# A change to a kernel

A Trainium2 kernel in raw Bass. Each change is traced through the code before it is run; then its result is given, and at the end why.

## The inputs

From the reference program:

~~~python
D_MODEL = 1024
BATCH = 1
SEQ = 128
DEPTH = 2
DEC_BATCH = 1
DEC_SEQ = 256
PAST_LEN = 128
GRID_W = 64
BLOCK_Q = 128
N_HEADS = 8
N_KV_HEADS = 2
HEAD_DIM = 64
Q_PER_KV = N_HEADS // N_KV_HEADS
ATTN_W = N_HEADS * HEAD_DIM
KV_W = N_KV_HEADS * HEAD_DIM
N_FREQ = HEAD_DIM // 4
ROPE_THETA = 10000.0
CHUNK = 128
SGU_GROUPS = 4
SGU_W = 512
SGU_GW = SGU_W // SGU_GROUPS
R_HEADS = 8
R_HEAD = 64
RW = R_HEADS * R_HEAD
LORA_W = 64
LORA_A = 64
LORA_G = 128
CONV_W = 3
DECAY_SCALE = 0.606531
GN_EPS = 64e-5
N_BRANCH = 3
N_EXPERTS = 64
TOP_K = 6
D_EXPERT = 128
D_SHARED = 256
ROUTED_SCALE = 2.5
EPS = 1e-6
IN_SIZES = (ATTN_W, KV_W, KV_W, SGU_W, SGU_W, 3 * RW, 2 * LORA_W, 2 * LORA_A, LORA_G, N_BRANCH * D_MODEL)
N_IN = ATTN_W + 2 * KV_W + 2 * SGU_W + 3 * RW + 2 * LORA_W + 2 * LORA_A + LORA_G + N_BRANCH * D_MODEL
kernel_name = 'hybrid_dit_prefix_ctx_step'
~~~

The reference program's inputs, by name, type and shape:

~~~text
x_prompt: float32 [1, 128, 1024]
x_sample: float32 [1, 256, 1024]
cache_k: float32 [1, 2, 128, 2, 64]
cache_v: float32 [1, 2, 128, 2, 64]
state_wkv: float32 [1, 2, 2, 8, 64, 64]
c: float32 [1, 1024]
c_ctx: float32 [1024]
mod_w: float32 [2, 1024, 6144]
mod_b: float32 [2, 6144]
norm1_g: float32 [2, 1024]
norm2_g: float32 [2, 1024]
w_in: float32 [2, 1024, 6784]
q_norm: float32 [2, 64]
k_norm: float32 [2, 64]
sgu_norm_g: float32 [2, 512]
sgu_ws: float32 [2, 4, 128, 128]
sgu_bs: float32 [2, 4, 128]
rwkv_conv: float32 [2, 3, 1536]
rwkv_w0: float32 [2, 2, 512]
rwkv_w2: float32 [2, 2, 64, 512]
rwkv_a0: float32 [2, 2, 512]
rwkv_a2: float32 [2, 2, 64, 512]
rwkv_g2: float32 [2, 128, 512]
rwkv_k_k: float32 [2, 512]
rwkv_k_a: float32 [2, 512]
rwkv_r_k: float32 [2, 8, 64]
rwkv_ln_g: float32 [2, 512]
rwkv_ln_b: float32 [2, 512]
proj_attn: float32 [2, 512, 1024]
proj_sgu: float32 [2, 512, 1024]
proj_rwkv: float32 [2, 512, 1024]
w_out: float32 [2, 1024, 1024]
router_w: float32 [2, 1024, 64]
router_bias: float32 [2, 64]
exp_gate: float32 [2, 64, 1024, 128]
exp_up: float32 [2, 64, 1024, 128]
exp_down: float32 [2, 64, 128, 1024]
sh_gate: float32 [2, 1024, 256]
sh_up: float32 [2, 1024, 256]
sh_down: float32 [2, 256, 1024]
~~~

## The kernel

This version passes the check below. Parts that the changes do not touch are left out, as marked.

~~~python
from contextlib import ExitStack
import numpy as np
import concourse.bass as bass
from concourse import mybir
F32 = mybir.dt.float32
F32R = mybir.dt.float32r
U32 = mybir.dt.uint32
ALU = mybir.AluOpType
ACT = mybir.ActivationFunctionType
AX = mybir.AxisListType.X
P = 128
D = 1024
KD = D // P
# ... lines 14 to 18 left out
HD = 64
QT = 4
DECAY = 0.606531
# ... lines 22 to 25 left out
SLOTS = 2
SLOT_W = KD * 3 * P
C_MOD = 0
MOD_A, MOD_B = 6, 10
C_IN = C_MOD + MOD_A
C_MODB = C_IN + 10
C_MERGE = C_MODB + MOD_B
# ... lines 33 to 39 left out
    at, out = 0, {}
# ... lines 41 to 44 left out
MAT, N_MAT = offsets([("sgu_ws", 512), ("w2", 512), ("a2", 512), ("g2", 512), ("router", KD * N_EXP),
                      ("ctx_kT", P), ("ctx_v", P), ("state0", 512)])
VEC, N_VEC = offsets([("g1", KD), ("g2n", KD), ("mod_b", 48), ("qn", 1), ("kn", 1), ("sgu_g", 4),
                      ("conv", 36), ("w0", 8), ("a0", 8), ("k_k", 4), ("k_a", 4), ("r_k", 4),
# ... lines 49 to 53 left out
CVW = 386
CV_AT = [0, 129, 257]
LEVELS = 7
# ... lines 57 to 59 left out
SCANS = [(0, 0), (1, 0), (0, 1), (1, 2), (0, 2), (1, 1)]
def program(nc, xT, weights, params, rows, consts, yT, new_k, new_v, new_s, depth=DEPTH):
    combine_dram = nc.dram_tensor("combine", (N_EXP + SHARED, T), F32).ap()
    with ExitStack() as ctx:
# ... lines 64 to 82 left out
        small = sb("small", [P, 64])
        epscol = sb("epscol", [P, 4])
        ps = ctx.enter_context(nc.psum_tensor("ps", [P, 8, 512], F32))
# ... lines 86 to 89 left out
        def v_(name, i=0, n=1):
            return vec[:, VEC[name] + i:VEC[name] + i + n]
        def m_(name, n=512):
            return mat[:, MAT[name]:MAT[name] + n]
# ... lines 94 to 96 left out
        def at(off, *shape):
            n = int(np.prod(shape))
            assert off + n <= ARENA, (off, shape)
            a = arena[:, off:off + n]
            if len(shape) == 2:
                a = a.rearrange("p (a b) -> p a b", a=shape[0])
            if len(shape) == 3:
                a = a.rearrange("p (a b c) -> p a b c", a=shape[0], b=shape[1])
            return a
# ... lines 106 to 110 left out
        XW, XA, XG = (at(i * T, T) for i in range(3))
# ... lines 112 to 128 left out
        RS1 = at(A0 + 8 * T, T)
        H1 = at(A0 + 9 * T, KD, T)
        CV = at(ARENA - 12 * CVW, 12, CVW)
        B1 = A0
        KK = at(B1, QT, CVW); B1 += QT * CVW
        VTM = at(B1, NT, 512); B1 += NT * 512
        KS = at(B1, QT, CVW); B1 += QT * CVW
# ... lines 136 to 156 stand in the diff
        E_SQ = at(E0, QT, T)
        E_RS = at(E0 + 4 * T, QT, T)
        E_B = at(E0 + 8 * T, QT, T)
        MG_hi = rounded("MG_hi", 0, KD, T)
        MG_lo = rounded("MG_lo", 8 * T, KD, T)
        GT = at(16 * T, 2, 3, T)
# ... lines 163 to 191 left out
        def lsem(name):
            s = sem(name)
            layer_sems.append(s)
            return s
        slot_filled = [lsem(f"slot{s}_filled") for s in range(SLOTS)]
        slot_taken = [lsem(f"slot{s}_taken") for s in range(SLOTS)]
        hi_ready, parts_used = lsem("hi_ready"), lsem("parts_used")
        e_hi, e_lo, e_down, e_prod, e_hid_hi = (lsem(n) for n in ("e_hi", "e_lo", "e_down", "e_prod", "e_hid_hi"))
        mod_row_filled, mod_row_ready, modb_filled, modb_ready = (
            lsem(n) for n in ("mod_row_filled", "mod_row_ready", "modb_filled", "modb_ready"))
# ... lines 202 to 206 left out
        raw_zeroed = lsem("raw_zeroed")
        qsq_ready, qsq_summed, qroot_ready, qk_normed = (lsem(n) for n in ("qsq_ready", "qsq_summed", "qroot_ready", "qk_normed"))
        rot_filled, qk_ready = lsem("rot_filled"), lsem("qk_ready")
        kout_filled, kout_ready, kv_written = lsem("kout_filled"), lsem("kout_ready"), lsem("kv_written")
        s_filled, s_max, p_exp, p_ready = (lsem(n) for n in ("s_filled", "s_max", "p_exp", "p_ready"))
        pt_filled, pt_ready, pv_filled, oattn_ready = (lsem(n) for n in ("pt_filled", "pt_ready", "pv_filled", "oattn_ready"))
# ... lines 213 to 219 stand in the diff
        block_ready = lsem("block_ready")
        y_filled, y_ready, xy_filled, inv_ready = (lsem(n) for n in ("y_filled", "y_ready", "xy_filled", "inv_ready"))
        sh_ready, r_filled, r_ready, u_filled, u_ready = (lsem(n) for n in ("sh_ready", "r_filled", "r_ready", "u_filled", "u_ready"))
        os_filled, os_ready = lsem("os_filled"), lsem("os_ready")
        state_written = lsem("state_written")
        state_ready = lsem("state_ready")
# ... lines 226 to 264 left out
        def take_lo(eng, do, m):
            eng.wait_ge(hi_ready, m + 1)
            n = raw_of(m)
            do(eng.tensor_tensor(W_lo[m % 2][:, :], slot[n % SLOTS][:, :], W_hi[m % 2][:, :].bitcast(F32), ALU.subtract),
               slot_taken[n % SLOTS], n // SLOTS + 1)
        @block.sync
        def _(eng):
            eng.dma_start(con[:, :], consts).then_inc(const_landed, 16)
            eng.dma_start(X[:, :, :], xT.rearrange("(k p) t -> p k t", p=P)).then_inc(const_landed, 16)
            with eng.Fori(0, depth) as layer:
# ... lines 275 to 283 left out
                eng.dma_start(row[:, :], rows[bass.ds(layer, 1), :].to_broadcast([P, N_ROW])).then_inc(par_landed, 16)
                with eng.Fori(1, N_CHUNKS // SLOTS) as i:
                    for s in range(SLOTS):
                        eng.wait_ge(slot_taken[s], i)
# ... lines 288 to 296 left out
        def _(eng):
            do0 = InOrder(eng, pool_ready)
            for i, v in enumerate((EPS, 1e-12, GN_EPS, 0.0)):
# ... lines 300 to 305 left out
            with eng.Fori(0, depth) as layer:
# ... lines 307 to 310 left out
                for n, (d, c) in enumerate(SCANS):
                    for lv in range(LEVELS):
                        for g in range(2):
                            eng.wait_ge(gram_ready, 8 * n + 4 * g + 4)
                            if n or lv:
                                eng.wait_ge(y_filled, 2 * LEVELS * n + 2 * lv + g - 1)
                            if lv == 1:
                                eng.wait_ge(inv_ready, 2 * LEVELS * n + g + 1)
                            m = CON["level"] + (d * LEVELS + lv) * P
                            do(eng.tensor_tensor(BL[:, g, :].rearrange("p (u t) -> p u t", u=4),
                                                 G[:, 4 * g:4 * g + 4, 0:P],
                                                 con[:, None, m:m + P].to_broadcast([P, 4, P]), ALU.mult), block_ready)
                eng.wait_ge(ct_written, 16)
                def weight_rows(i):
                    for s in range(SLOTS):
                        eng.dma_start(CBC[:, s, :], combine_dram[bass.ds(i * SLOTS + s, 1), :]
                                      .to_broadcast([P, T])).then_inc(row_landed[s], 16)
# ... lines 328 to 334 left out
        def _(eng):
# ... lines 336 to 339 left out
            with eng.Fori(0, depth) as layer:
                do = InOrder(eng, act_step)
                def norm_input(squares, SQ, summed, root, RS):
                    do(eng.activation(SQ[:, :, :], X[:, :, :], ACT.Square), squares)
                    eng.wait_ge(summed, 1)
                    do(eng.activation(RS, ps[:, 1, 0:T], ACT.Sqrt, bias=epscol[:, 0:1], scale=1.0 / D), root)
                def mod_rows(c, bank):
                    eng.wait_ge(mod_row_filled, c + 1)
                    do(eng.activation(mod_row[:, c % 2, :], ps[0:2, bank, 0:3 * P], ACT.Copy), mod_row_ready)
                for c in range(MOD_A):
                    mod_rows(c, 2 + c % 2)
# ... lines 351 to 353 left out
                for c in range(10):
                    if c == 4:
                        for j in range(5):
                            eng.wait_ge(qsq_summed, j + 1)
                            do(eng.activation(RS5[:, j, :], ps[:, 4 + j % 4, 0:T], ACT.Sqrt, bias=epscol[:, 0:1],
                                              scale=1.0 / HD), qroot_ready)
                    for n, dst, func in zip(Z_ACT, (XG, XW, XA), (ACT.Sigmoid, ACT.Tanh, ACT.Copy)):
# ... lines 361 to 372 left out
                for u in range(24 + 2):
                    if u < 24:
# ... lines 375 to 378 left out
                        do(eng.activation(PM[:, u % 3, 0:n], ps[:, 4 + u % 3, 0:n], ACT.Exp,
                                          bias=att_small[:, 1, u:u + 1], scale=HD ** -0.5,
# ... lines 381 to 391 left out
                for t in range(NT):
                    do(eng.activation(SSQ, SV[:, t, :], ACT.Square, accum_out=small[:, t:t + 1]))
                do(eng.activation(small[:, 4:7], small[:, 0:3], ACT.Sqrt, bias=epscol[:, 0:1], scale=1.0 / 512), sv_root)
                eng.wait_ge(kksq_ready, 1)
                for j in range(QT):
                    eng.wait_ge(kk_summed, j + 1)
                    do(eng.activation(G[:, 4 + j, 0:CVW - 1], ps[:, 4 + j, 0:CVW - 1], ACT.Sqrt, bias=epscol[:, 1:2]), kk_root)
# ... lines 399 to 428 stand in the diff
                                          ps[:, b, 0:QT * HD].rearrange("p (j i) -> p j i", j=QT), ACT.Copy), r_ready)
                    eng.wait_ge(u_filled, n + 1)
                    do(eng.activation(USB, ps[:, 3, :], ACT.Copy, scale=-1.0), u_ready)
                eng.dma_start(new_s[bass.ds(layer, 1), :, :].rearrange("l p n -> (l p) n"),
                              SOUT.rearrange("p d n -> p (d n)")).then_inc(state_written, 16)
                for j in range(QT):
                    eng.wait_ge(gn_summed, QT + j + 1)
                    do(eng.activation(E_RS[:, j, :], ps[:, 4 + j, 0:T], ACT.Sqrt, bias=epscol[:, 2:3], scale=1.0 / HD), gn_root)
# ... lines 437 to 440 left out
                for n in range(KD):
                    for b in range(3):
# ... lines 443 to 445 left out
                        do(eng.activation(GT[:, n % 2, b, :], ps[:, b, 0:T], ACT.Sigmoid), g_ready)
# ... lines 447 to 452 left out
                do(eng.activation(SC, ps[:, 0, 0:NT * N_EXP].rearrange("p (t e) -> p t e", t=NT), ACT.Sigmoid), score_ready)
# ... lines 454 to 456 left out
                def hi_part(i, s, part, used, count):
# ... lines 458 to 462 left out
                    o = slice(part * D, (part + 1) * D)
# ... lines 464 to 487 left out
        def _(eng):
            eng.wait_ge(const_landed, 32)
            with eng.Fori(0, depth) as layer:
                do = InOrder(eng, dve_step)
                def sum2(out, a, b, op=ALU.add, s=None):
# ... lines 493 to 495 left out
                def add_mod_b(a, b, bank, col, s=None):
                    do(eng.tensor_tensor(mod[:, a:b, :], ps[:, bank, col:col + 2 * (b - a)].rearrange("p (m g) -> p m g", g=2),
                                         v_("mod_b", a, b - a)[:, :, None].to_broadcast([P, b - a, 2]), ALU.add), s)
                def amplitude(i, g, m):
                    do(eng.tensor_scalar(amp[:, i, :, :], mod[:, m * KD:(m + 1) * KD, :], 1.0, None, ALU.add))
                    do(eng.tensor_tensor(amp[:, i, :, :], amp[:, i, :, :],
                                         v_(g, 0, KD)[:, :, None].to_broadcast([P, KD, 2]), ALU.mult))
                add_mod_b(0, 3 * MOD_A, 0, 0)
                amplitude(0, "g1", 1)
                def modulated(i, shift, root, RS, H, ready):
                    eng.wait_ge(root, 1)
                    do(eng.reciprocal(RS, RS))
                    do(eng.tensor_tensor(H, X[:, :, :], RS[:, None, :].to_broadcast([P, KD, T]), ALU.mult))
                    for g, (a, b) in enumerate(GROUPS):
                        for k in range(KD):
                            do(eng.tensor_scalar(H[:, k, a:b], H[:, k, a:b], amp[:, i, k, g:g + 1],
                                                 mod[:, shift * KD + k, g:g + 1], ALU.mult, ALU.add))
                    do(eng.tensor_copy(H_hi[:, :, :], H), ready)
                    do(eng.tensor_tensor(H_lo[:, :, :], H, H_hi[:, :, :].bitcast(F32), ALU.subtract), ready)
# ... lines 515 to 517 left out
                def out_of(n, dst, src):
                    eng.wait_ge(z_filled, n + 1)
                    do(eng.tensor_copy(dst, src), z_dve)
                for c in range(10):
                    for n in Z_OF[c]:
                        bank = ps[:, n % 4, :]
                        if n < 5:
                            out_of(n, QK[:, n, :], bank[:, 0:T])
                        elif n == 5:
                            out_of(n, VT, bank[:, 0:T].rearrange("p (t n) -> p t n", t=NT))
                        elif n < 10:
                            out_of(n, SU[:, n - 6, :], bank[:, 0:T])
                        elif n < 13:
                            out_of(n, SV[:, n - 10, 0:256], bank[:, 0:256])
                        elif n < 16:
                            out_of(n, SV[:, n - 13, 256:512], bank[:, 0:256])
                        elif n not in Z_ACT:
# ... lines 535 to 537 left out
                            do(eng.tensor_copy(RAW[:, n - 17, 1:1 + CTX], bank[:, 0:CTX]))
                            do(eng.tensor_copy(RAW[:, n - 17, 2 + CTX:2 + T], bank[:, CTX:T]), z_dve)
# ... lines 540 to 544 left out
                do(eng.scalar_tensor_tensor(QK[:, 0:4, :], QK[:, 0:4, :], v_("qn"), RS5[:, 0:4, :], ALU.mult, ALU.mult))
                do(eng.scalar_tensor_tensor(QK[:, 4, :], QK[:, 4, :], v_("kn"), RS5[:, 4, :], ALU.mult, ALU.mult), qk_normed)
# ... lines 547 to 551 left out
                do(eng.tensor_tensor(QK[:, :, CTX:T], SQ5[:, :, CTX:T], ROT5, ALU.add), qk_ready)
                for u in range(24 + 9):
                    if u < 24:
# ... lines 555 to 557 left out
                        do(eng.tensor_scalar(att_small[:, 1, u:u + 1], att_small[:, 0, u:u + 1], -HD ** -0.5, None,
# ... lines 559 to 571 left out
                do(eng.reciprocal(small[:, 8:11], small[:, 4:7]))
                for t in range(NT):
                    do(eng.tensor_scalar(SV[:, t, :], SV[:, t, :], small[:, 8 + t:9 + t], None, ALU.mult), sv_normed)
                for g in range(4):
                    eng.wait_ge(sgu_filled, g + 1)
                    do(eng.scalar_tensor_tensor(SGT, ps[:, g % 2, 0:T].rearrange("p (t i) -> p t i", t=NT),
                                                v_("sgu_g", g),
                                                row[:, None, ROW["sgu_b"] + g * P:ROW["sgu_b"] + (g + 1) * P]
                                                .to_broadcast([P, NT, P]), ALU.mult, ALU.add), sgu_drained)
                    do(eng.tensor_tensor(o_sgu[:, g, :], SGT.rearrange("p t i -> p (t i)"), SU[:, g, :], ALU.mult))
                for j in range(12):
                    w = [v_("conv", i * 12 + j) for i in range(3)]
                    o = CV[:, j, 0:CVW - 1]
                    do(eng.tensor_scalar(o, RAW[:, j, 0:385], w[0], None, ALU.mult))
                    do(eng.scalar_tensor_tensor(o, RAW[:, j, 1:386], w[1], o, ALU.mult, ALU.add))
                    do(eng.scalar_tensor_tensor(o, RAW[:, j, 2:387], w[2], o, ALU.mult, ALU.add), cv_ready)
                R_, K_, V_ = CV[:, 0:4, :], CV[:, 4:8, :], CV[:, 8:12, :]
                W1 = CVW - 1
                for j in range(QT):
                    do(eng.tensor_scalar(KK[:, j, 0:W1], K_[:, j, 0:W1], v_("k_k", j), None, ALU.mult))
                do(eng.tensor_tensor(G[:, 0:4, 0:W1], KK[:, :, 0:W1], KK[:, :, 0:W1], ALU.mult), kksq_ready)
# ... lines 593 to 605 stand in the diff
                        do(eng.tensor_tensor_scan(dst, one, src, 0.0, ALU.mult, ALU.add))
# ... lines 607 to 638 stand in the diff
                            k = 2 * LEVELS * n + 2 * lv + g + 1
                            if lv == 0:
                                eng.wait_ge(y_filled, k)
                                eye = ident[:, None, :].to_broadcast([P, 4, P])
                                do(eng.tensor_tensor(XG4[:, :, 0, :], eye, ps[:, g, :].rearrange("p (u t) -> p u t", u=4), ALU.subtract))
                                do(eng.tensor_tensor(XG4[:, :, 1, :], eye, BL[:, g, :].rearrange("p (u t) -> p u t", u=4),
                                                     ALU.subtract), inv_ready)
                            elif lv < LEVELS - 1:
                                eng.wait_ge(xy_filled, 2 * (LEVELS - 1) * n + 2 * (lv - 1) + g + 1)
                                do(eng.tensor_tensor(XG4, XG4, ps[:, 4 + 2 * g:6 + 2 * g, :].rearrange(
                                    "p a (u x t) -> p (a u) x t", u=2, x=2), ALU.subtract), inv_ready)
                            else:
# ... lines 651 to 656 stand in the diff
                    do(eng.tensor_copy(O_, src)) if first else do(eng.tensor_tensor(O_, O_, src, ALU.add))
                    to = (SOUT if c == 0 else SL)[:, d, :].rearrange("p (j i) -> p j i", j=QT)
                    src = ps[:, 5, 0:QT * HD].rearrange("p (j i) -> p j i", j=QT)
# ... lines 660 to 666 stand in the diff
                    do(eng.scalar_tensor_tensor(E_B[:, j, :], ps[:, j, 0:T], -1.0 / HD, E_B[:, j, :], ALU.mult, ALU.add))
                do(eng.tensor_tensor(E_SQ, E_B, E_B, ALU.mult), gn_ready)
                eng.wait_ge(gn_root, QT)
                do(eng.reciprocal(E_RS, E_RS))
                do(eng.tensor_tensor(E_B, E_B, E_RS, ALU.mult))
                for j in range(QT):
                    do(eng.tensor_scalar(E_B[:, j, :], E_B[:, j, :], v_("ln_g", j), v_("ln_b", j), ALU.mult, ALU.add), gn_done)
                for j in range(QT):
                    for (a, b), o in zip(GROUPS, (0, 129)):
                        do(eng.scalar_tensor_tensor(E_SQ[:, j, a:b], R_[:, j, o:o + b - a], v_("r_k", j),
                                                    KS[:, j, o:o + b - a], ALU.mult, ALU.mult), bonus_ready)
                for j in range(QT):
# ... lines 679 to 681 left out
                    do(eng.tensor_tensor(E_B[:, j, :], E_B[:, j, :], E_RS[:, j, :], ALU.add))
# ... lines 683 to 687 left out
                for n in range(KD):
# ... lines 689 to 692 left out
                    do(eng.tensor_tensor(MT[:, 0, :], MT[:, 0, :], MT[:, 1, :], ALU.add))
                    do(eng.tensor_tensor(MT[:, 0, :], MT[:, 0, :], MT[:, 2, :], ALU.add))
                    do(eng.tensor_copy(MG_hi[:, n, :], MT[:, 0, :]))
                    do(eng.tensor_tensor(MG_lo[:, n, :], MT[:, 0, :], MG_hi[:, n, :].bitcast(F32), ALU.subtract), mg_ready)
                    take_lo(eng, do, S_MERGE + n + 2)
                amplitude(1, "g2n", 4)
                def residual(n, gate, src, s):
                    for g, (a, b) in enumerate(GROUPS):
                        do(eng.scalar_tensor_tensor(X[:, n, a:b], src[:, a:b], mod[:, gate * KD + n, g:g + 1],
                                                    X[:, n, a:b], ALU.mult, ALU.add), s)
# ... lines 703 to 709 left out
                do(eng.tensor_tensor(BI, SC, row[:, None, ROW["router_b"]:ROW["router_b"] + N_EXP]
                                     .to_broadcast([P, NT, N_EXP]), ALU.add))
# ... lines 712 to 715 left out
                for t in range(NT):
                    do(eng.tensor_tensor(EQ, c_("iota", N_EXP)[:, None, :].to_broadcast([P, TOP_K, N_EXP]),
                                         TOPF[:, t, 0:TOP_K, None].to_broadcast([P, TOP_K, N_EXP]), ALU.is_equal))
                    do(eng.tensor_reduce(CB[:, t, :], EQ.rearrange("p k e -> p e k"), AX, ALU.add))
                do(eng.tensor_tensor(CB, CB, SC, ALU.mult))
                do(eng.tensor_reduce(small[:, 24:27], CB, AX, ALU.add))
                do(eng.reciprocal(small[:, 28:31], small[:, 24:27]))
                for t in range(NT):
                    do(eng.tensor_scalar(CB[:, t, :], CB[:, t, :], small[:, 28 + t:29 + t], ROUTED_SCALE,
# ... lines 725 to 727 left out
                def lo_part(i, s, part):
                    o = slice(part * D, (part + 1) * D)
                    eng.wait_ge(e_hi, (i * SLOTS + s) * 3 + part + 1)
                    eng.tensor_tensor(W_lo[s][:, o], slot[s][:, o], W_hi[s][:, o].bitcast(F32), ALU.subtract)\
                       .then_inc(slot_taken[s] if part == 2 else e_lo, 1)
                def dve_expert(i, s, split=True):
# ... lines 734 to 749 left out
                    eng.tensor_tensor(HID_lo[:, s, :], TS[:, s, :], HID_hi[:, s, :].bitcast(F32), ALU.subtract)\
# ... lines 751 to 770 left out
        def _(eng):
            eng.wait_ge(const_landed, 32)
            eng.wait_ge(csil_ready, 1)
            with eng.Fori(0, depth) as layer:
                owed = []
                def release(n):
                    owed.append(parts_used)
                def matmul(*args, **kw):
                    mm = eng.matmul(*args, **kw)
                    if owed:
                        mm.then_inc(owed.pop(0), 1)
                    return mm
                def parts(m):
                    n = raw_of(m)
                    eng.wait_ge(slot_taken[n % SLOTS], n // SLOTS + 1)
                    return tuple(w[m % 2][:, :].rearrange("p (k n) -> p k n", k=KD) for w in (W_hi, W_lo))
                def product(out, w, act, k_n=KD, swap=False):
                    n = 0
                    for k in range(k_n):
                        for a_, b_ in ((1, 0), (0, 1), (0, 0)):
                            x, y = w[a_](k), act[b_](k)
# ... lines 792 to 804 stand in the diff
                        mm = matmul(ps[:, bank, col + 2 * m:col + 2 * m + 2], mod_row[:, c % 2, m * P:(m + 1) * P],
                                    ident[0:2, 0:2], start=True, stop=True)
                    return mm
                for c in range(MOD_A):
                    mod_chunk(c, 2 + c % 2)
                    if c:
                        mod_turn(c - 1, 0, 6 * (c - 1))
                mod_turn(MOD_A - 1, 0, 6 * (MOD_A - 1)).then_inc(mod_filled, 1)
# ... lines 813 to 833 left out
                for c in range(10):
# ... lines 835 to 850 left out
                    else:
                        for m, n in enumerate(Z_OF[c]):
                            z_tile(n, w, m * P)
                    release(S_IN + c)
                    if c == 3:
                        eng.drain().then_inc(owed.pop(0), 1)
# ... lines 857 to 861 left out
                eng.drain().then_inc(owed.pop(0), 1)
# ... lines 863 to 871 left out
                units = [(j, hh, t) for j in range(QT) for hh in range(2) for t in range(NT)]
                def scores(u):
                    j, hh, t = units[u]
                    r = slice(hh * HD, (hh + 1) * HD)
# ... lines 876 to 881 left out
                    else:
                        matmul(ps[:, b, 0:P], q, m_("ctx_kT", P)[r, :], start=True, stop=True)
# ... lines 884 to 893 left out
                def values(u):
                    j, hh, t = units[u]
                    r = slice(hh * HD, (hh + 1) * HD)
                    eng.wait_ge(pt_ready, u + 1)
                    if j >= 2 and hh == 0 and t == 0:
                        eng.wait_ge(oattn_ready, j - 1)
                    v = [VT[:, 0, r]] if t == 0 else [m_("ctx_v", P)[:, r], VT[:, 1, r], VT[:, 2, r]]
                    for kb, vb in enumerate(v):
# ... lines 902 to 913 left out
                for g in range(4):
                    if g >= 2:
                        eng.wait_ge(sgu_drained, g - 1)
                    for t in range(NT):
                        mm = matmul(ps[:, g % 2, t * P:(t + 1) * P], SV[:, t, g * P:(g + 1) * P],
                                        m_("sgu_ws")[:, g * P:(g + 1) * P], start=True, stop=True)
                    mm.then_inc(sgu_filled, 1)
                eng.wait_ge(sgu_drained, 4)
                eng.wait_ge(kksq_ready, 1)
                for j in range(QT):
                    matmul(ps[:, 4 + j, 0:CVW - 1], heads, G[:, j, 0:CVW - 1], start=True, stop=True).then_inc(kk_summed, 1)
                for c in range(NT):
                    for j in range(QT):
# ... lines 927 to 950 stand in the diff
                            mm = eng.transpose(ps[:, b, j * P:(j + 1) * P], src[:, j, :], ident)
                    mm.then_inc(tm_filled, 1)
                    for u in range(8):
# ... lines 954 to 963 stand in the diff
                            k = 2 * LEVELS * n + 2 * lv + g
                            eng.wait_ge(block_ready, k + 1)
                            if lv >= 1:
                                eng.wait_ge(inv_ready, k - 1)
                            if lv >= 2:
                                eng.wait_ge(y_ready, 2 * (LEVELS - 1) * n + 2 * (lv - 2) + g + 1)
                            for q in range(4):
# ... lines 971 to 976 stand in the diff
                            k = 2 * (LEVELS - 1) * n + 2 * (lv - 1) + g
                            eng.wait_ge(y_ready, k + 1)
                            if lv == 1:
                                eng.wait_ge(gram_ready, 8 * n + 8)
                            for q in range(4):
                                u, y = 4 * g + q, YS[:, g, q * P:(q + 1) * P]
                                if lv < LEVELS - 1:
# ... lines 984 to 989 left out
                    eng.wait_ge(tm_ready, 2 * n + 2)
                    eng.wait_ge(y_ready, 2 * (LEVELS - 1) * (n + 1))
                    if c:
                        eng.wait_ge(sh_ready, len([x for x in SCANS[:n + 1] if x[1]]))
                    for u in range(8):
                        j, hh = u // 2, half[u % 2]
                        out = ps[:, (2, 0)[u % 2], j * HD:(j + 1) * HD]
                        vt = VTM[:, c, u * HD:(u + 1) * HD]
                        if c:
                            matmul(out, AR[hh, j, 0:P], SH[hh, j, :], start=True, stop=False)
                        mm = matmul(out, G[:, u, 2 * P:3 * P], vt, start=(c == 0), stop=True)
# ... lines 1001 to 1006 stand in the diff
                    mm.then_inc(u_filled, 1)
                    eng.wait_ge(u_ready, n + 1)
                    for u in range(8):
                        j, hh = u // 2, half[u % 2]
                        o = slice(u * HD, (u + 1) * HD)
                        out = ps[hh, 4, j * P:(j + 1) * P]
                        if c:
                            matmul(out, SH[hh, j, :], AR[hh, j, P:2 * P], start=True, stop=False)
                        matmul(out, USB[:, o], G[:, u, P:2 * P], start=(c == 0), stop=False)
                        matmul(out, VTM[:, c, o], G[:, u, 3 * P:4 * P], start=False, stop=True)
                    for u in range(8):
                        j, hh = u // 2, half[u % 2]
                        o = slice(u * HD, (u + 1) * HD)
                        out = ps[hh, 5, j * HD:(j + 1) * HD]
                        matmul(out, BTM[:, o], USB[:, o], start=True, stop=False)
                        mm = matmul(out, KTM[:, o], VTM[:, c, o], start=False, stop=True)
                    mm.then_inc(os_filled, 1)
# ... lines 1024 to 1032 left out
                for j in range(QT):
                    matmul(ps[:, 4 + j, 0:T], m_("g2")[:, j * P:(j + 1) * P], XG, start=True, stop=True).then_inc(gn_summed, 1)
                for n in range(KD):
# ... lines 1036 to 1048 left out
                    for b, o in enumerate((o_attn, o_sgu, o_rwkv)):
# ... lines 1050 to 1053 left out
                    if odd:
                        owed.append(slot_taken[raw % SLOTS])
# ... lines 1056 to 1069 left out
                for t in range(NT):
                    for k in range(KD):
                        mm = matmul(ps[:, 0, t * N_EXP:(t + 1) * N_EXP], H2[:, k, t * P:(t + 1) * P],
                                        m_("router")[:, k * N_EXP:(k + 1) * N_EXP], start=(k == 0), stop=(k == KD - 1))
# ... lines 1074 to 1079 left out
                def half_of(s, bank, part):
                    w = tuple(lambda k, x=x: x[s][:, part * D + k * P:part * D + (k + 1) * P] for x in (W_hi, W_lo))
                    return product(ps[:, bank, 0:T], w, tokens(0, T))
                def down(s, start, stop):
                    for t in range(NT):
                        for h in range(2):
                            o = slice(2 * D + h * 512, 2 * D + (h + 1) * 512)
                            for n, (x, w) in enumerate(((HID_lo, W_hi), (HID_hi, W_lo), (HID_hi, W_hi))):
# ... lines 1088 to 1090 left out
                def pe_expert(i, s, start=False):
                    e, (j, q) = i * SLOTS + s, ((i, 0) if s == 1 else (i - 1, 1))
                    first = isinstance(e, int) and e == 0
                    eng.wait_ge(e_lo, e * 2 + 1)
                    if not first:
# ... lines 1096 to 1098 left out
                    if not first:
                        eng.wait_ge(e_prod, e)
                    half_of(s, 7, 1).then_inc(e_up, 1)
                    if not first:
                        eng.wait_ge(e_hid, e)
                        eng.wait_ge(slot_taken[q], j + (C_EXP // SLOTS + 1))
# ... lines 1105 to 1111 left out
                eng.wait_ge(slot_taken[1], C_EXP // SLOTS + ROUNDS)
# ... lines 1113 to 1121 left out
def constants():
# ... lines 1123 to 1127 left out
    put("heads", (i[:, None] // HD == i[None] // HD))
    put("ones", np.ones((P, P)))
    f = HD // 4
# ... lines 1131 to 1143 left out
    for d in range(2):
# ... lines 1145 to 1147 left out
        for lv in range(LEVELS):
            b = 1 << lv
            put("level", strict & (s_ // (2 * b) == t_ // (2 * b)) & (s_ // b != t_ // b), (d * LEVELS + lv) * P)
    put("iota", np.broadcast_to(np.arange(N_EXP), (P, N_EXP)))
    return out
def lay_out(a):
# ... lines 1154 to 1159 left out
    for l in range(L):
        for n in range(16):
            W[l, C_MOD + n if n < MOD_A else C_MODB + n - MOD_A] = by_k(a["mod_w"][l][:, n * 384:(n + 1) * 384], 3).reshape(P, -1)
# ... lines 1163 to 1165 left out
        q = q.reshape(D, 2, 4, HD).transpose(0, 2, 1, 3).reshape(D, 512)
# ... lines 1167 to 1170 left out
        pa = a["proj_attn"][l].reshape(2, 4, HD, D).transpose(1, 0, 2, 3).reshape(512, D)
# ... lines 1172 to 1193 left out
    mat("w2", a["rwkv_w2"].reshape(L, P, 512))
    mat("a2", a["rwkv_a2"].reshape(L, P, 512))
# ... lines 1196 to 1199 left out
    s = a["state_wkv"][0].reshape(L, 2, 4, 2, HD, HD)
    mat("state0", s.transpose(0, 3, 5, 1, 2, 4).reshape(L, P, 512))
# ... lines 1202 to 1208 left out
    vec("w0", a["rwkv_w0"].reshape(L, 8, P))
    vec("a0", a["rwkv_a0"].reshape(L, 8, P))
    for name, src in (("k_k", "rwkv_k_k"), ("k_a", "rwkv_k_a"), ("r_k", "rwkv_r_k"), ("ln_g", "rwkv_ln_g"), ("ln_b", "rwkv_ln_b")):
        vec(name, a[src].reshape(L, 4, P))
# ... lines 1213 to 1218 left out
def kernel(**inputs):
# ... lines 1220 to 1229 left out
    kv = (1, DEPTH, CTX, 2, HD)
# ... lines 1231 to 1234 left out
~~~

## The check

Each version is built for the chip and then run in the instruction-level simulator with its race detector on. The run must end, and the outputs must be finite and agree with the reference within bounds. A version can fail by a data race, a semaphore race, a deadlock, NaN or inf, wrong values, a read of memory that it has not written, or a refusal by the build. The simulator fills memory that was never written with NaN and refuses most reads of bytes that still belong to an earlier tile.

## Change 1, to the kernel above

~~~diff
--- before.py
+++ after.py
@@ -136,21 +136,20 @@
         SG = at(B1, QT, P); B1 += 512
         SA = at(B1, QT, P); B1 += 512
         CUM = at(B1, QT, P); B1 += 512
-        CX = at(B1, QT, P); B1 += 512
-        EP = at(B1, QT, P); B1 += 512
         BE = at(B1, QT, P); B1 += 512
-        AR = at(B1, QT, 2 * P); B1 += 1024
+        ARS = at(B1, 2, QT * 2 * P); B1 += 2048
+        AR2 = [ARS[:, i, :].rearrange("p (j t) -> p j t", j=QT) for i in range(2)]
+        BTM = at(B1, 512); B1 += 512
         KTM = at(B1, 512); B1 += 512
-        KA, BTM = SG, EP.rearrange("p j t -> p (j t)")
+        KA = SG
         G = at(B1, 8, 512); B1 += 4096
         XX = at(B1, 8, 2, P); B1 += 2048
         BL = at(B1, 2, 512); B1 += 1024
         YS = at(B1, 2, 512); B1 += 1024
         SH = at(B1, QT, HD); B1 += 256
-        SL = at(B1, 2, QT * HD); B1 += 512
+        SL = m_("state0").rearrange("p (d n) -> p d n", d=2)
         SOUT = at(B1, 2, QT * HD); B1 += 512
-        HALF = at(B1, QT); B1 += 4
-        EH = at(B1, QT); B1 += 4
+        HALF, EH2 = small[:, 32:36], (small[:, 36:40], small[:, 40:44])
         assert B1 <= ARENA - 12 * CVW, (B1, ARENA - 12 * CVW)
         RSB, USB = YS[:, 0, :], YS[:, 1, :]
         E0 = A0 + 2 * QT * CVW + NT * 512
@@ -213,7 +212,8 @@
         sv_summed, sv_root, sv_normed, sgu_filled, sgu_drained = (lsem(n) for n in ("sv_summed", "sv_root", "sv_normed", "sgu_filled", "sgu_drained"))
         cv_ready, kksq_ready, kk_summed, kk_root, kk_ready = (lsem(n) for n in ("cv_ready", "kksq_ready", "kk_summed", "kk_root", "kk_ready"))
         vtm_filled, vtm_ready = lsem("vtm_filled"), lsem("vtm_ready")
-        wa_filled, gate_ready, cum_ready, exp_ready, px_ready = (lsem(n) for n in ("wa_filled", "gate_ready", "cum_ready", "exp_ready", "px_ready"))
+        wa_filled, decay_ready, rate_ready, cum_ready, exp_ready = (
+            lsem(n) for n in ("wa_filled", "decay_ready", "rate_ready", "cum_ready", "exp_ready"))
         keys_ready = lsem("keys_ready")
         tm_filled, tm_ready = lsem("tm_filled"), lsem("tm_ready")
         gram_filled, gram_ready = lsem("gram_filled"), lsem("gram_ready")
@@ -399,30 +399,44 @@
                 for c in range(NT):
                     eng.wait_ge(vtm_filled, c + 1)
                     do(eng.activation(VTM[:, c, :], ps[:, c, :], ACT.Copy), vtm_ready)
+                def decays(n):
+                    d = SCANS[n][0]
+                    eng.wait_ge(wa_filled, n + 1)
+                    for j in range(QT):
+                        do(eng.activation(SG[:, j, :], ps[:, 2, j * P:(j + 1) * P], ACT.Sigmoid,
+                                          bias=v_("w0", d * 4 + j)), decay_ready)
+                def rates(n):
+                    d = SCANS[n][0]
+                    for j in range(QT):
+                        do(eng.activation(SA[:, j, :], ps[:, 3, j * P:(j + 1) * P], ACT.Sigmoid,
+                                          bias=v_("a0", d * 4 + j)), rate_ready)
+                def exponentials(n):
+                    AR = AR2[n % 2]
+                    eng.wait_ge(cum_ready, n + 1)
+                    do(eng.activation(AR[:, :, 0:P], AR[:, :, 0:P], ACT.Exp, scale=-DECAY))
+                    do(eng.activation(AR[:, :, P:2 * P], CUM, ACT.Exp, scale=-DECAY))
+                    do(eng.activation(CUM, CUM, ACT.Exp, scale=DECAY))
+                    do(eng.activation(EH2[n % 2], HALF, ACT.Exp, scale=-DECAY), exp_ready)
+                decays(0)
+                rates(0)
+                exponentials(0)
                 for n, (d, c) in enumerate(SCANS):
-                    eng.wait_ge(wa_filled, n + 1)
-                    if n:
-                        eng.wait_ge(os_filled, n)
-                    for j in range(QT):
-                        do(eng.activation(SG[:, j, :], ps[:, 0, j * P:(j + 1) * P], ACT.Sigmoid,
-                                          bias=v_("w0", d * 4 + j)))
-                    for j in range(QT):
-                        do(eng.activation(SA[:, j, :], ps[:, 1, j * P:(j + 1) * P], ACT.Sigmoid,
-                                          bias=v_("a0", d * 4 + j)), gate_ready)
-                    eng.wait_ge(cum_ready, n + 1)
-                    do(eng.activation(EP, CUM, ACT.Exp, scale=-DECAY))
-                    do(eng.activation(CUM, CUM, ACT.Exp, scale=DECAY))
-                    do(eng.activation(CX, CX, ACT.Exp, scale=-DECAY))
-                    do(eng.activation(EH, HALF, ACT.Exp, scale=-DECAY), exp_ready)
-                    for c2 in range(2 * n, min(2 * n + 2, MOD_B)):
-                        mod_rows(MOD_A + c2, 6 + c2 % 2)
                     eng.wait_ge(tm_filled, n + 1)
                     do(eng.activation(BTM, ps[:, 2, :], ACT.Copy), tm_ready)
                     do(eng.activation(KTM, ps[:, 3, :], ACT.Copy), tm_ready)
+                    more = n + 1 < len(SCANS)
+                    if more:
+                        decays(n + 1)
                     for lv in range(1, LEVELS):
                         for g in range(2):
                             eng.wait_ge(y_filled, 2 * LEVELS * n + 2 * lv + g + 1)
                             do(eng.activation(YS[:, g, :], ps[:, g, :], ACT.Copy), y_ready)
+                        if more and lv == 1:
+                            rates(n + 1)
+                        if more and lv == 2:
+                            exponentials(n + 1)
+                        if 2 * n < MOD_B and lv in (4, 5):
+                            mod_rows(MOD_A + 2 * n + lv - 4, lv - 2)
                     eng.wait_ge(r_filled, n + 1)
                     for hh, b in enumerate((2, 0)):
                         do(eng.activation(RSB.rearrange("p (j h i) -> p j h i", j=QT, h=2)[:, :, hh, :],
@@ -593,13 +607,11 @@
                 eng.wait_ge(kk_root, 4)
                 do(eng.reciprocal(G[:, 4:8, 0:W1], G[:, 4:8, 0:W1]))
                 do(eng.tensor_tensor(KK[:, :, 0:W1], KK[:, :, 0:W1], G[:, 4:8, 0:W1], ALU.mult), kk_ready)
-                do(eng.tensor_copy(SL, m_("state0").rearrange("p (d n) -> p d n", d=2)))
                 do(eng.tensor_scalar(small[:, 16:20], v_("k_a", 0, 4), -1.0, 1.0, ALU.mult, ALU.add))
-                for n, (d, c) in enumerate(SCANS):
-                    a, b = CV_AT[c], CV_AT[c] + P
-                    first = c not in [x[1] for x in SCANS[:n]]
-                    eng.wait_ge(gate_ready, 4 * n + 4)
+                def sum_decays(n):
+                    d, AR = SCANS[n][0], AR2[n % 2]
                     for j in range(QT):
+                        eng.wait_ge(decay_ready, 4 * n + j + 1)
                         src, dst, one = SG[:, j, :], CUM[:, j, :], ones
                         if d:
                             src, dst, one = src[:, ::-1], dst[:, ::-1], one[:, ::-1]
@@ -607,32 +619,40 @@
                     last = CUM[:, :, 0:1] if d else CUM[:, :, P - 1:P]
                     do(eng.tensor_scalar(HALF[:, :, None], last, 0.5, None, ALU.mult))
                     do(eng.tensor_tensor(CUM, CUM, HALF[:, :, None].to_broadcast([P, QT, P]), ALU.subtract))
-                    do(eng.tensor_tensor(CX, CUM, SG, ALU.subtract), cum_ready)
+                    do(eng.tensor_tensor(AR[:, :, 0:P], CUM, SG, ALU.subtract), cum_ready)
+                def scale_queries(n):
+                    a, AR = CV_AT[SCANS[n][1]], AR2[n % 2]
+                    eng.wait_ge(rate_ready, 4 * n + 4)
                     eng.wait_ge(exp_ready, n + 1)
-                    do(eng.tensor_tensor(AR[:, :, 0:P], KK[:, :, a:b], CX, ALU.mult))
-                    do(eng.tensor_tensor(AR[:, :, P:2 * P], R_[:, :, a:b], EP, ALU.mult))
+                    do(eng.tensor_tensor(AR[:, :, 0:P], KK[:, :, a:a + P], AR[:, :, 0:P], ALU.mult))
+                    do(eng.tensor_tensor(AR[:, :, P:2 * P], R_[:, :, a:a + P], AR[:, :, P:2 * P], ALU.mult))
                     do(eng.tensor_tensor(BE, SA, CUM, ALU.mult))
-                    do(eng.tensor_tensor(BE, BE, KK[:, :, a:b], ALU.mult))
+                    do(eng.tensor_tensor(BE, BE, KK[:, :, a:a + P], ALU.mult))
+                def scale_keys(n):
+                    a = CV_AT[SCANS[n][1]]
                     for j in range(QT):
                         do(eng.tensor_scalar(SA[:, j, :], SA[:, j, :], v_("k_a", j), small[:, 16 + j:17 + j],
                                              ALU.mult, ALU.add))
-                    do(eng.tensor_tensor(SA, SA, K_[:, :, a:b], ALU.mult))
-                    if first:
-                        do(eng.tensor_copy(KS[:, :, a:b], SA))
+                    do(eng.tensor_tensor(SA, SA, K_[:, :, a:a + P], ALU.mult))
+                    if SCANS[n][1] in [x[1] for x in SCANS[:n]]:
+                        do(eng.tensor_tensor(KS[:, :, a:a + P], KS[:, :, a:a + P], SA, ALU.add))
                     else:
-                        do(eng.tensor_tensor(KS[:, :, a:b], KS[:, :, a:b], SA, ALU.add))
+                        do(eng.tensor_copy(KS[:, :, a:a + P], SA))
                     do(eng.tensor_tensor(KA, SA, CUM, ALU.mult), keys_ready)
-                    if 2 * n < MOD_B:
-                        eng.wait_ge(modb_filled, n + 1)
-                        add_mod_b(3 * (MOD_A + 2 * n), 3 * (MOD_A + 2 * n + 2), 5, 0, modb_ready)
-                    if c:
-                        do(eng.tensor_tensor(SH, SL[:, d, :].rearrange("p (j i) -> p j i", j=QT),
-                                             EH[:, :, None].to_broadcast([P, QT, HD]), ALU.mult), sh_ready)
+                def centre_state(n):
+                    do(eng.tensor_tensor(SH, SL[:, SCANS[n][0], :].rearrange("p (j i) -> p j i", j=QT),
+                                         EH2[n % 2][:, :, None].to_broadcast([P, QT, HD]), ALU.mult), sh_ready)
+                sum_decays(0)
+                scale_queries(0)
+                scale_keys(0)
+                for n, (d, c) in enumerate(SCANS):
+                    first = c not in [x[1] for x in SCANS[:n]]
+                    more = n + 1 < len(SCANS)
                     mask = con[:, None, CON["causal"] + d * 2 * P:CON["causal"] + (d + 1) * 2 * P].to_broadcast([P, 2, 2 * P])
                     for u in range(8):
                         eng.wait_ge(gram_filled, 8 * n + u + 1)
                         do(eng.tensor_tensor(G[:, u, :].rearrange("p (a t) -> p a t", a=2),
-                                             ps[:, 4 + u % 4, :].rearrange("p (a t) -> p a t", a=2), mask, ALU.mult), gram_ready)
+                                             ps[:, 4 + (u + 2) % 4, :].rearrange("p (a t) -> p a t", a=2), mask, ALU.mult), gram_ready)
                     for lv in range(LEVELS):
                         for g in range(2):
                             XG4 = XX[:, 4 * g:4 * g + 4, :, :]
@@ -651,6 +671,11 @@
                                 eng.wait_ge(xy_filled, 2 * (LEVELS - 1) * n + 2 * (lv - 1) + g + 1)
                                 do(eng.tensor_tensor(XG4[:, :, 1, :], XG4[:, :, 1, :], ps[:, 4 + 2 * g, :].rearrange(
                                     "p (u t) -> p u t", u=4), ALU.subtract), inv_ready)
+                        if more and 1 <= lv <= 3:
+                            (sum_decays, scale_queries, scale_keys)[lv - 1](n + 1)
+                        if 2 * n < MOD_B and lv == LEVELS - 1:
+                            eng.wait_ge(modb_filled, n + 1)
+                            add_mod_b(3 * (MOD_A + 2 * n), 3 * (MOD_A + 2 * n + 2), 3, 3 * P, modb_ready)
                     eng.wait_ge(os_filled, n + 1)
                     O_ = o_rwkv[:, :, c * P:(c + 1) * P]
                     src = ps[:, 4, :].rearrange("p (j t) -> p j t", j=QT)
@@ -660,7 +685,9 @@
                     if c:
                         do(eng.tensor_tensor(SH, SH, src, ALU.add))
                         src = SH
-                    do(eng.tensor_tensor(to, src, EH[:, :, None].to_broadcast([P, QT, HD]), ALU.mult), state_ready)
+                    do(eng.tensor_tensor(to, src, EH2[n % 2][:, :, None].to_broadcast([P, QT, HD]), ALU.mult), state_ready)
+                    if more and SCANS[n + 1][1]:
+                        centre_state(n + 1)
                 do(eng.tensor_copy(E_B, o_rwkv[:, :, :]), gn_ready)
                 for j in range(QT):
                     eng.wait_ge(gn_summed, j + 1)
@@ -792,13 +819,14 @@
                             mm = matmul(out, *((y, x) if swap else (x, y)), start=(n == 0), stop=(n == 3 * k_n - 1))
                             n += 1
                     return mm
-                def mod_chunk(c, bank):
+                def mod_chunk(c, bank, k0=0, k1=KD):
                     n = C_MOD + c if c < MOD_A else C_MODB + c - MOD_A
                     w = landed(eng, n).rearrange("p (k n) -> p k n", k=KD)
-                    for k in range(KD):
+                    for k in range(k0, k1):
                         mm = matmul(ps[0:2, bank, 0:3 * P], csil[:, k, :], w[:, k, :], start=(k == 0), stop=(k == KD - 1))
-                    mm.then_inc(mod_row_filled, 1)
-                    owed.append(slot_taken[n % SLOTS])
+                    if k1 == KD:
+                        mm.then_inc(mod_row_filled, 1)
+                        owed.append(slot_taken[n % SLOTS])
                 def mod_turn(c, bank, col):
                     eng.wait_ge(mod_row_ready, c + 1)
                     for m in range(3):
@@ -927,24 +955,20 @@
                         mm = eng.transpose(ps[:, c, j * P:(j + 1) * P], CV[:, 8 + j, CV_AT[c]:CV_AT[c] + P], ident)
                     mm.then_inc(vtm_filled, 1)
                 eng.wait_ge(vtm_ready, NT)
+                half = [slice(0, HD), slice(HD, P)]
+                def decay_and_rate(n):
+                    d, c = SCANS[n]
+                    for x, b, name in ((XW, 2, "w2"), (XA, 3, "a2")):
+                        for j in range(QT):
+                            mm = matmul(ps[:, b, j * P:(j + 1) * P], m_(name)[half[d], j * P:(j + 1) * P],
+                                        x[half[d], c * P:(c + 1) * P], start=True, stop=True)
+                    mm.then_inc(wa_filled, 1)
+                decay_and_rate(0)
                 for n, (d, c) in enumerate(SCANS):
-                    r = slice(d * HD, (d + 1) * HD)
-                    half = [slice(0, HD), slice(HD, P)]
-                    if n:
-                        eng.wait_ge(state_ready, n)
-                        eng.wait_ge(u_ready, n)
-                    for x, b, name in ((XW, 0, "w2"), (XA, 1, "a2")):
-                        for j in range(QT):
-                            mm = matmul(ps[:, b, j * P:(j + 1) * P], m_(name)[r, j * P:(j + 1) * P],
-                                            x[r, c * P:(c + 1) * P], start=True, stop=True)
-                    mm.then_inc(wa_filled, 1)
-                    if 2 * n < MOD_B:
-                        for c2 in (2 * n, 2 * n + 1):
-                            mod_chunk(MOD_A + c2, 6 + c2 % 2)
-                        for c2 in (2 * n, 2 * n + 1):
-                            mm = mod_turn(MOD_A + c2, 5, 6 * (c2 % 2))
-                        mm.then_inc(modb_filled, 1)
-                        eng.wait_ge(modb_ready, n + 1)
+                    more = n + 1 < len(SCANS)
+                    AR = AR2[n % 2]
+                    if n == 0:
+                        eng.wait_ge(rate_ready, 4)
                     eng.wait_ge(keys_ready, n + 1)
                     for b, src in ((2, BE), (3, KA)):
                         for j in range(QT):
@@ -954,10 +978,12 @@
                         j, hh = u // 2, half[u % 2]
                         if u == 0:
                             eng.wait_ge(kk_ready, 1)
+                        if u == 2 and n:
+                            eng.wait_ge(state_ready, n)
                         if u >= 4:
                             eng.wait_ge(gram_ready, 8 * n + u - 3)
-                        matmul(ps[:, 4 + u % 4, 0:2 * P], BE[hh, j, :], AR[hh, j, :], start=True, stop=True)
-                        matmul(ps[:, 4 + u % 4, 2 * P:4 * P], KA[hh, j, :], AR[hh, j, :], start=True,
+                        matmul(ps[:, 4 + (u + 2) % 4, 0:2 * P], BE[hh, j, :], AR[hh, j, :], start=True, stop=True)
+                        matmul(ps[:, 4 + (u + 2) % 4, 2 * P:4 * P], KA[hh, j, :], AR[hh, j, :], start=True,
                                    stop=True).then_inc(gram_filled, 1)
                     for lv in range(LEVELS):
                         for g in range(2):
@@ -971,6 +997,19 @@
                                 mm = matmul(ps[:, g, q * P:(q + 1) * P], BL[:, g, q * P:(q + 1) * P],
                                                 ident if lv == 0 else XX[:, 4 * g + q, 0, :], start=True, stop=True)
                             mm.then_inc(y_filled, 1)
+                        if lv == 0 and more:
+                            eng.wait_ge(tm_ready, 2 * n + 2)
+                            decay_and_rate(n + 1)
+                        if 2 * n < MOD_B and 2 <= lv < LEVELS - 1:
+                            c2 = 2 * n + (lv - 2) // 2
+                            if lv == 2:
+                                eng.wait_ge(rate_ready, 4 * n + 8)
+                            mod_chunk(MOD_A + c2, 2 + c2 % 2, lv % 2 * QT, lv % 2 * QT + QT)
+                        if 2 * n < MOD_B and lv == LEVELS - 1:
+                            eng.wait_ge(mod_row_ready, MOD_A + 2 * n + 2)
+                            for c2 in (2 * n, 2 * n + 1):
+                                mm = mod_turn(MOD_A + c2, 3, 3 * P + 6 * (c2 % 2))
+                            mm.then_inc(modb_filled, 1)
                         for g in range(2):
                             if lv == 0:
                                 continue
@@ -1001,6 +1040,8 @@
                     mm.then_inc(r_filled, 1)
                     eng.wait_ge(r_ready, 2 * n + 2)
                     eng.wait_ge(inv_ready, 2 * LEVELS * (n + 1))
+                    if 2 * n < MOD_B:
+                        eng.wait_ge(modb_ready, n + 1)
                     for u in range(8):
                         o = slice(u * HD, (u + 1) * HD)
                         mm = matmul(ps[:, 3, o], XX[:, u, 1, :], RSB[:, o], start=True, stop=True)
~~~

### Trace

1. Hunks in order.
- H1: `CX`, `EP` go; `AR` becomes two buffers `AR2`; `BTM` gets its own space; `SL` aliases `m_("state0")`; `HALF`, `EH2` move to `small[:, 32:44]`.
- H2: `gate_ready` splits into `decay_ready` and `rate_ready`; `px_ready` goes.
- H3 (ACT): `decays` reads bank 2, `rates` bank 3, both hoisted for n+1; `mod_rows` at lv 4, 5 on banks 2, 3; the wait `os_filled, n` goes.
- H4-H7 (DVE): `sum_decays`, `scale_queries`, `scale_keys` hoisted to lv 1-3; gram banks `4 + (u + 2) % 4`; `add_mod_b` from bank 3, column 384; `centre_state` at the end of a scan.
- H8-H12 (PE): `mod_chunk` in halves; `decay_and_rate` on banks 2, 3; waits `state_ready`, `u_ready` at the scan head go; `state_ready` at u == 2; `modb_ready` before the u matmuls.

2. Space. Old: SG, SA, CUM, CX, EP, BE 3072, AR 1024, KTM 512, SL 512, HALF and EH 8 = 5128 words. New: SG, SA, CUM, BE 2048, ARS 2048, BTM, KTM 1024 = 5120. The arena shrinks by 8 words. Printed uses of `small` end at column 31.

3. Prologue. PE waits `vtm_ready, NT` (bank 2 read), then writes banks 2, 3 and sets `wa_filled` 1. ACT `decays(0)` waits for it; `rates(0)` follows on the same queue. `sum_decays(0)` waits `decay_ready` j+1. PE waits `rate_ready, 4` and `keys_ready, 1` before transposing into banks 2, 3. Closed, given that `InOrder` (left out) chains each engine's instructions.

4. Transposes of scan n ≥ 1 into banks 2, 3, without the `u_ready, n` wait. Bank 3 is read by the USB copy of scan n-1; PE itself ran `eng.wait_ge(u_ready, n + 1)` in that scan. Bank 2's RSB read is covered by `r_ready, 2 * n + 2`. Both waits precede on PE.

5. `decay_and_rate(n + 1)` at lv 0 overwrites banks 2, 3 after `tm_ready, 2 * n + 2`, the BTM and KTM copies. `decays(n + 1)` writes SG = KA. Readers of KA(n): transposes and gram matmuls, issued before the matmul that raises `wa_filled` n+2; the Trainium skill, "PSUM — Partial Sum Buffer", states that matmuls complete in program order. The DVE write of KA(n) precedes `keys_ready`, which PE waited on. SA in `rates(n + 1)` is covered the same way.

6. BE, KA, CUM, AR rewritten by DVE at lv 1-3. DVE has waited `gram_filled` 8n+8, so PE has finished with BE, KA. `AR2[(n+1) % 2]` was last read in scan n-1, before `os_filled` n, which DVE waited on. AR(n), read late in scan n, is the other buffer. `EH2[(n+1) % 2]` was last read by the state update of n-1, which precedes `cum_ready` n+2 on DVE. KA(n+1) over SG(n+1): same DVE chain, after the subtraction.

7. Deadlock among hoisted waits, n = 0. DVE after lv 1 waits `decay_ready` 5..8; ACT runs `decays(1)` before its lv loop, needing `wa_filled` 2 from PE lv 0, needing `tm_ready` 2, already given. ACT after lv 2 waits `cum_ready` 2, given after DVE lv 1, which needs only `y_ready` of lv 1. DVE after lv 2 waits `exp_ready` 2; ACT gets there after `y_filled` lv 2, which needs the `inv_ready` of lv 1. No cycle. PE at lv 2 waits `rate_ready` 8, raised after ACT's lv 1 copies. For n = 4 the count is 24 = 6 scans × 4; n = 5 has 2n = 10, not below `MOD_B`, so skips.

8. `mod_chunk` halves. lv 2: c2 = 2n, bank 2, k 0..3; lv 3: k 4..7; lv 4, 5: c2 = 2n+1, bank 3. `rate_ready` 4n+8 covers the ACT reads of both banks. Between the halves only banks 0, 1, 4-7 get `start=True`, so the group's written-bits stay. `landed` is left out; it now runs twice per chunk. ACT `mod_rows(6 + 2n, 2)` after lv 4 waits `mod_row_filled` 7+2n, raised at PE lv 3; bank 3 after lv 5, raised at PE lv 5 after `y_filled`. `owed.append` is popped by the next `matmul`, which at lv 3 and 5 is an xy matmul with q = 0; the increment `xy_filled` sits on the last one by the counts, lines left out.

9. `mod_row[:, c % 2]` overwrite: the prior reader is `mod_turn` of scan n-1, earlier on PE than `mod_row_filled`. `mod_turn` at lv 6 waits `mod_row_ready` 8+2n, so ACT has left bank 3; it writes columns 384..395; `add_mod_b` reads `col:col + 2 * 6` = 384..395. They match. Does ACT touch bank 3 beside that DVE read? Its next read waits `u_filled`, after PE's `modb_ready` n+1. The r matmuls into bank 2 wait `y_ready` 12(n+1), after `mod_rows` on ACT. Bank 0's lv 6 copy is covered by the same count.

10. Gram banks. u = 0, 1 go to banks 6, 7 before `state_ready`. Last DVE readers in scan n-1: lv 5 g = 1 (banks 6, 7), lv 6 g = 1 (bank 6); PE waited `inv_ready` 14n. u = 2, 3 write banks 4, 5 after `state_ready` n, raised after both DVE reads. u = 4 reuses bank 6 after `gram_ready` 8n+1. DVE uses the same formula. For n = 0, banks 4-7 follow `kk_ready` 1.

11. G and XX, BL. DVE writes G(n) after its `os_filled` n wait. POOL writes BL after `gram_ready` 8n+4g+4, unchanged. YS/USB: ACT writes `YS[:, 1]` at lv 1 after `y_filled` of scan n, later on PE than the os matmuls that read USB. BTM, KTM: written after `tm_filled` n+1, also later on PE than those matmuls; this replaces the removed `os_filled` wait.

12. SH and SL. `centre_state(n + 1)` runs for n+1 = 2..5, four `sh_ready` increments in the order PE counts (1, 2, 3, 4). SH's PE readers finished at `os_filled` n+1. n = 1→2: reads `SL[:, 0]`, the landed state0; n = 2 writes `SL[:, 0]`; scan 3 reads `SL[:, 1]` initial; scan 4 reads the d = 0 update; scan 5 the d = 1 update. `EH2[(n+1) % 2]` is ordered by the `exp_ready` wait in `scale_queries(n + 1)`. DVE now writes `mat`; the next layer's DMA into `mat` and its wait are left out. The removed copy was a DVE read of the same bytes a little earlier.

13. KS. `scale_keys` runs in scan order; the copy happens for n = 0, 2, 3 (c = 0, 1, 2), adds otherwise. The `mod` values from `add_mod_b` come from DVE before `amplitude(1, ...)`. In-place Exp on AR covers 0:P written by DVE, P:2P from CUM before CUM is overwritten; values match the old CX, EP.

14. Bank 0 at lv 0 of scan n: PE waited `r_ready` earlier; bank 1 was last read by ACT at lv 6, covered by `y_ready`. Banks 2, 3 after the loop: the last uses carry the old waits.

15. No printed line shows an unordered access, a cycle or a wrong index. The riskiest new access is bank 3, shared by `rates`, `mod_chunk`, `mod_turn`, `add_mod_b` and the u matmuls; `rate_ready, 4 * n + 8`, `mod_row_ready, MOD_A + 2 * n + 2` and `modb_ready, n + 1` close it. Residual risk lies in the left-out `landed` and `mat` reload. The version should pass.

Verdict before the run: it passes the check (chance of passing: 76 in 100).

### Result

The version passed the check.

## Why change 1 passed

A near version failed with a data race:

~~~text
PsumBankConflict: PSUM bank conflict (core 0): PE WRITE(ps) and the earlier Activation READ(ps) both use PSUM bank 3, partitions 0-31, and nothing orders them: the earlier instruction is Activation instruction #128 and engine PE is only synchronized with Activation instructions through #127.
Prior Instruction I-1072 : ACT Activation wait:S[mod_row_filled]>=8 out=[dt.float32@mod_row_set+384:[[768, 2], [1, 384]]] in=[dt.float32@ps_set+1536:[[4096, 2], [1, 384]], 0, 1, 0] func=ActivationFunctionType.Copy  update:S[mod_row_ready]++1
[cut]
~~~

From that version to this one:

~~~diff
--- before.py
+++ after.py
@@ -1007,4 +1007,5 @@
                             mod_chunk(MOD_A + c2, 2 + c2 % 2, lv % 2 * QT, lv % 2 * QT + QT)
                         if 2 * n < MOD_B and lv == LEVELS - 1:
+                            eng.wait_ge(mod_row_ready, MOD_A + 2 * n + 2)
                             for c2 in (2 * n, 2 * n + 1):
                                 mm = mod_turn(MOD_A + c2, 3, 3 * P + 6 * (c2 % 2))
~~~

The tightest spot is PSUM bank 3 at lv 6.

`mod_turn(c, ...)` waits only `mod_row_ready, c + 1`. For n = 0 the first call has c = 6, so it waits for 7. That covers ACT's copy out of bank 2, `mod_rows(6, 2)`. Yet it writes bank 3, columns 384..389, while `mod_rows(7, 3)` may still be reading `ps[0:2, 3, 0:384]`.

The near version's message names that read. It shows `mod_row_filled>=8` (c = 7), `ps_set+1536` (3 × 512) and `mod_row_set+384` (c % 2 = 1), and PE is synchronized one Activation instruction short. The PE write is cut from the message; the only PE writes between the added wait and the second call's own wait for 8 are the three matmuls of `mod_turn(6, 3, 384)`, so it is one of them.

The columns are disjoint. The deciding rule comes from the Trainium skill, "PSUM — Partial Sum Buffer": two engines on one bank and 32-partition quadrant collide even at different addresses. The message applies that rule to partitions 0-31.

The line `eng.wait_ge(mod_row_ready, MOD_A + 2 * n + 2)` waits for 8 and so covers both copies. In the kernel before the change, `mod_turn` wrote bank 5 while `mod_rows` read banks 6 and 7, so its own wait was enough.

`rate_ready, 4 * n + 8` and `modb_ready, n + 1` close two more of the bank's handovers; `tm_ready, 2 * n + 2` and `u_ready, n + 1` cover the KTM and USB copies out of it. Neither version was run on a chip.

The trace in hindsight. Step 9 decided it: "waits `mod_row_ready` 8+2n, so ACT has left bank 3". Step 15 named the same line. The trace did not note that `mod_turn`'s own wait, 7+2n, falls one short.

Two steps have false words, neither affecting the outcome:
- Step 2, "end at column 31": the last printed column is 30 (`small[:, 28:31]`).
- Step 7, "needs only `y_ready` of lv 1": the xy matmuls at lv 1 also wait `gram_ready, 8 * n + 8`, which is 8 and is raised earlier by DVE.

Steps 3 (`InOrder`), 8 (`landed`, `xy_filled`), 12 (`mat` reload) and 14 (waits after the loop) rested on left-out lines. The pass settles these doubts for the simulator only.

To carry over. When a change moves a PE write into a PSUM bank and 32-partition quadrant that another engine reads, even at other columns, check that a wait before the first such write covers the last read there. A helper's built-in wait may cover only its SBUF input.
